# A change to a kernel

A Trainium2 kernel in Tile. Each change is traced through the code before it is run; then its result is given, and at the end why.

## The inputs

From the reference program:

~~~python
D_MODEL = 2048
BATCH = 1
SEQ = 512
DEPTH = 1
HEAD_DIM = 64
A_Q_HEADS = 12
A_KV_HEADS = 4
A_GROUP = A_Q_HEADS // A_KV_HEADS
WINDOW = 128
BLOCK = 128
B_HEADS = 12
C_HEADS = 4
C_HEAD_DIM = 128
MEM_TOKENS = 256
N_BRANCHES = 3
A_WIDTH = A_Q_HEADS * HEAD_DIM
A_KV_WIDTH = A_KV_HEADS * HEAD_DIM
B_WIDTH = B_HEADS * HEAD_DIM
C_WIDTH = C_HEADS * C_HEAD_DIM
EPS = 1e-6
NEG = -1e30
IN_SIZES = (A_WIDTH, A_KV_WIDTH, A_KV_WIDTH, A_WIDTH,
            B_WIDTH, B_WIDTH, B_WIDTH, B_WIDTH, B_HEADS,
            C_WIDTH, C_WIDTH,
            N_BRANCHES * D_MODEL)
IN_WIDTH = sum(IN_SIZES)
IN_OFFSETS = tuple(int(o) for o in np.cumsum(IN_SIZES)[:-1])
kernel_name = "hybrid_swa_fox_memory_gated_block"
_drawn_inputs = setup_inputs
def setup_inputs(seed: int = 0) -> dict:
    key = jax.random.key(seed)
    ks = jax.random.split(key, 20)
    f32 = jnp.float32
    nrm = lambda k, shape: jax.random.normal(k, shape, f32)
    return {
        "x": nrm(ks[0], (BATCH, SEQ, D_MODEL)),
        "mem": nrm(ks[1], (BATCH, MEM_TOKENS, D_MODEL)),
        "norm_gain": 1.0 + 0.02 * nrm(ks[2], (DEPTH, D_MODEL)),
        "mem_norm_gain": 1.0 + 0.02 * nrm(ks[3], (DEPTH, D_MODEL)),
        "w_in": nrm(ks[4], (DEPTH, D_MODEL, IN_WIDTH)) * D_MODEL ** -0.5,
        "b_forget": 3.0 + 0.5 * nrm(ks[5], (DEPTH, B_HEADS)),
        "q_gain_a": 1.0 + 0.02 * nrm(ks[6], (DEPTH, HEAD_DIM)),
        "k_gain_a": 1.0 + 0.02 * nrm(ks[7], (DEPTH, HEAD_DIM)),
        "sinks_a": 0.5 * nrm(ks[8], (DEPTH, A_Q_HEADS)),
        "q_gain_b": 1.0 + 0.02 * nrm(ks[9], (DEPTH, HEAD_DIM)),
        "k_gain_b": 1.0 + 0.02 * nrm(ks[10], (DEPTH, HEAD_DIM)),
        "q_gain_c": 1.0 + 0.02 * nrm(ks[11], (DEPTH, C_HEAD_DIM)),
        "k_gain_c": 1.0 + 0.02 * nrm(ks[12], (DEPTH, C_HEAD_DIM)),
        "w_mem_kv": nrm(ks[13], (DEPTH, D_MODEL, 2 * C_WIDTH)) * D_MODEL ** -0.5,
        "w_branch_a": nrm(ks[14], (DEPTH, A_WIDTH, D_MODEL)) * A_WIDTH ** -0.5,
        "w_branch_b": nrm(ks[15], (DEPTH, B_WIDTH, D_MODEL)) * B_WIDTH ** -0.5,
        "w_branch_c": nrm(ks[16], (DEPTH, C_WIDTH, D_MODEL)) * C_WIDTH ** -0.5,
        "w_out": nrm(ks[17], (DEPTH, D_MODEL, D_MODEL)) * D_MODEL ** -0.5,
    }
def setup_inputs(seed=0):
    import zlib
    import numpy as np
    out = dict(_drawn_inputs(seed))
    spreads = {}
    factors = {'norm_gain': 8.0,
     'mem_norm_gain': 8.0,
     'b_forget': 2.972,
     'q_gain_a': 8.0,
     'k_gain_a': 8.0,
     'sinks_a': 200.0,
     'q_gain_b': 8.0,
     'k_gain_b': 8.0,
     'q_gain_c': 8.0,
     'k_gain_c': 8.0}
    for name, (base, spread) in spreads.items():
        noise = np.random.default_rng([zlib.crc32(name.encode()), seed]).standard_normal(out[name].shape)
        drawn = base * np.exp(spread * noise) if base else spread * noise
        out[name] = __import__('jax').numpy.asarray(drawn.astype(out[name].dtype))
    for name, factor in factors.items():
        out[name] = (out[name] * factor).astype(out[name].dtype)
    return out
~~~

## The kernel

This version passes the check below. Parts that the changes do not touch are left out, as marked.

~~~python
import heapq
import itertools
from contextlib import ExitStack
import numpy as np
import concourse.bass as bass
import concourse.tile as tile
from concourse import mybir
from concourse._compat import with_exitstack
from concourse.masks import make_identity
F32 = mybir.dt.float32
F32R = mybir.dt.float32r
AF = mybir.ActivationFunctionType
# ... lines 13 to 15 left out
P = 128
D = 2048
S = 512
M = 256
KT = D // P
NT = S // P
EPS = 1e-6
NEG = -1e30
QA, KA, VA, ZA = 0, 768, 1024, 1280
QB, KB, VB, ZB, FB = 2048, 2816, 3584, 4352, 5120
QC, ZC, GATE = 5132, 5644, 6156
UK = 2
# ... lines 28 to 34 stand in the diff
@with_exitstack
def tile_hybrid_block(ctx, tc, xT, x, memT, mem, ng, mng, w_in, b_forget, gqa, gka, sinks, gqb, gkb, gqc, gkc,
                      w_mem, w_a, w_b, w_c, w_out, relm, out):
# ... lines 38 to 47 stand in the diff
    cp.tile([P, 96], F32, name="lead")
    ident = cp.tile([P, P], F32, name="ident")
# ... lines 50 to 57 stand in the diff
    mngt = cp.tile([P, KT], F32, name="mngt")
    ac.dma_start(out=ngt, in_=ng)
    gains = {}
    mhalf = cp.tile([P, 8], F32, name="mhalf")
    po.memset(mhalf, -0.5)
    ac.activation(relt[:, :8], mhalf, AF.Exp)
    def late_constants():
        sy.dma_start(out=mngt, in_=mng)
        sy.dma_start(out=bfor, in_=b_forget.partition_broadcast(P))
        sy.dma_start(out=nsink, in_=sinks.partition_broadcast(P))
        later(20, lambda: po.tensor_scalar(nsink, nsink, -1.0, None, op0=ALU.mult))
        sy.dma_start(out=relt, in_=relm)
# ... lines 70 to 85 left out
    ysd = {n: nc.dram_tensor(f"ys_{n}", (k * P, S), F32, kind="Internal").ap() for n, k in (("A", 6), ("B", 6), ("C", 4))}
    gdr = [nc.dram_tensor(f"gates_{i}", (S, D), F32, kind="Internal").ap() for i in range(3)]
    ytd = nc.dram_tensor("y_T", (D, S), F32, kind="Internal").ap()
    cnt = [0]
    agenda, seq = [], itertools.count()
    clock = [0.0]
    def at_slot(t, f):
        heapq.heappush(agenda, (t, next(seq), f))
    def later(dt, f):
        at_slot(clock[0] + dt, f)
    def tick():
        clock[0] += 0.5
        while agenda and agenda[0][0] <= clock[0]:
            heapq.heappop(agenda)[2]()
        for c in list(chains):
            c.advance()
    def flush():
        assert not chains
        while agenda:
            heapq.heappop(agenda)[2]()
    chains = []
    free = {"T": 2, "P": 2, "PT": 1, "Q": 3, "KH": 3, "KL": 2, "bias": 2, "cb": 2}
    def release(*names):
        for n in names:
            free[n] += 1
    class Chain:
        def __init__(self, base, steps):
            self.base = base
            self.steps = list(steps)
            chains.append(self)
        def advance(self):
            while self.steps and self.base + self.steps[0][0] <= clock[0]:
                o, takes, f = self.steps[0]
                if any(free[n] < takes.count(n) for n in takes):
                    self.base = clock[0] + 0.5 - o
                    return
                for n in takes:
                    free[n] -= 1
                self.steps.pop(0)
# ... lines 125 to 136 stand in the diff
                src = w[r0:r0 + 2 * P, c0:c0 + cn].rearrange("(k p) n -> p k n", p=P)
            else:
# ... lines 139 to 148 stand in the diff
            if cnt[0] < 2:
                low()
            else:
                later(0.5 + 0.5 * i, low)
            res.append((hi, lo, n))
        return res
    def psum_pj(name):
        return ps.tile([P, 512], F32, tag="pj", bufs=4, name=name)
# ... lines 157 to 169 stand in the diff
                name, segs, kind, act, evac, pre, u, nu, banks = self.units[j]
                if pre is not None and kind != "mem":
# ... lines 172 to 185 stand in the diff
            last = u == nu - 1
            if kind == "mem":
                work = [(2 * c + t, c, 0, t) for c in range(2) for t in range(2)]
            elif last:
                work = [(b, k, k, b) for b in range(4) for k in range(UK)]
            else:
                work = [(b, k, k, b) for k in range(UK) for b in range(4)]
# ... lines 193 to 197 left out
            fresh = set(banks) if u == 0 else set()
            seqs = []
            for b, w, k, t in work:
                hi, lo, n = ws[w]
# ... lines 202 to 211 left out
            done = 0
# ... lines 213 to 226 left out
    tokp = tok.__enter__()
    early = tc.tile_pool(name="early", bufs=1)
    earlyp = early.__enter__()
    acc = earlyp.tile([P, UK, S], F32, name="acc")
    def x_part(u, t, k):
        g = ngt[:, u * UK + k:u * UK + k + 1]
        ac.activation(ah[u][:, k, :], t[:, k, :], AF.Copy, scale=g)
        return lambda: ve.scalar_tensor_tensor(out=al[u][:, k, :], in0=t[:, k, :], scalar=g, in1=f32(ah[u][:, k, :]),
# ... lines 235 to 249 stand in the diff
            low()
            res.append((hi, lo, n))
        later(1, lambda: ac.activation(acc, t, AF.Square))
        return res
    def load_x(u):
        if u == 0:
            return
        t = earlyp.tile([P, UK, S], F32, tag="xraw", bufs=3, name=f"xraw{u}")
        sy.dma_start(out=t, in_=xT[u * UK * P:(u + 1) * UK * P, :].rearrange("(k p) n -> p k n", p=P))
# ... lines 259 to 287 left out
        def load(t, c):
            r = earlyp.tile([P, 1024], F32, tag="xtok", bufs=2, name=f"xt{t}{c}")
            sy.dma_start(out=r, in_=mem[t * P:(t + 1) * P, c * 1024:(c + 1) * 1024])
            later(10, lambda: ac.activation(r, r, AF.Square, accum_out=ss[:, t, c:c + 1]))
# ... lines 292 to 301 left out
    def normalise(t, nh, hd, name, wait, bare=None):
# ... lines 303 to 319 left out
        later(wait + 3, scale)
    toks = {}
    klt, kcnt = [], [0]
    def evac_qk(key, tag, n, hd, bufs, scale=rstd, nt=NT, after=None, wait=0.5):
        nh = n // hd
        state = {}
        def f(b, pb, c0=0):
            if after is not None:
                after(b, pb)
            if b == 0:
                state["t"] = tokp.tile([P, nt, n], F32, tag=tag, bufs=bufs, name=f"t_{key}")
            t = state["t"]
            if scale is None:
                ac.copy(t[:, b, :], pb[:, c0:c0 + n])
            else:
                ac.activation(t[:, b, :], pb[:, c0:c0 + n], AF.Copy, scale=scale[:, b:b + 1])
            normalise(t[:, b, :], nh, hd, f"{key}{b}", wait, b if scale is None else None)
            if b == nt - 1:
                toks[key] = t
        return f
    def evac_v(key, nh):
        state = {}
        def f(b, pb, c0=0):
            if b == 0:
                state["v"] = tokp.tile([P, NT, nh, P], F32R, tag="V", bufs=1, name=f"V_{key}")
            v = state["v"]
            n = nh * 64
            src = pb[:, c0:c0 + n].rearrange("p (h d) -> p h d", d=64)
            ac.activation(v[:, b, :, 0:64], src, AF.Copy, scale=rstd[:, b:b + 1])
            ve.scalar_tensor_tensor(out=v[:, b, :, 64:128], in0=src, scalar=rstd[:, b:b + 1],
                                    in1=f32(v[:, b, :, 0:64]), op0=ALU.mult, op1=ALU.subtract)
            if b == NT - 1:
                toks[key] = v
# ... lines 353 to 355 left out
        ve.scalar_tensor_tensor(out=fl[:, b, :], in0=pb[:, 384:396], scalar=rstd[:, b:b + 1], in1=bfor,
                                op0=ALU.mult, op1=ALU.add)
# ... lines 358 to 387 left out
        rows = earlyp.tile([12, S], F32, name="f_rows")
# ... lines 389 to 392 left out
        ve.tensor_tensor_scan(cr, rows, zero, 0.0, op0=ALU.add, op1=ALU.add)
        sy.dma_start(out=cdram, in_=cr)
# ... lines 395 to 404 left out
    at = Attn()
    def tbank(name):
        return ps.tile([P, 512], F32, tag="T", bufs=2, name=name)
    def sbank(name):
        return ps.tile([P, 512], F32, tag="S", bufs=2, name=name)
    def avbank(name):
        return ps.tile([P, 512], F32, tag="T", bufs=2, name=name)
# ... lines 412 to 433 left out
    def split(dst_hi, dst_lo, src):
        ac.copy(dst_hi, src)
        def low():
            ve.tensor_tensor(dst_lo, src, f32(dst_hi), op=ALU.subtract)
            release("T")
        later(0.5, low)
    def pv_out(av, dst, half, name):
        def copy():
            tmp = tokp.tile([P, 512], F32, tag="sc", bufs=2, name=name)
            ac.copy(tmp[0:64, :], av[64:128, :])
            later(1, lambda: add(tmp))
        def add(tmp):
            ve.tensor_tensor(dst, av[0:64, :], tmp[0:64, :], op=ALU.add)
            release("T")
        later(0.5, copy)
# ... lines 449 to 455 left out
    def head_B(h, kv):
# ... lines 457 to 475 left out
        def sb(i):
            n = (i + 1) * P
            bi = at.p.tile([P, S], F32, tag="bias", bufs=2, name=f"biB{h}_{i}")
# ... lines 479 to 482 left out
        def s2(g):
            p = s["p"]
            if g == 0:
                s["hi"] = at.p.tile([P, 1280], F32R, tag="PH", bufs=1, name=f"phB{h}")
                s["lo"] = at.p.tile([P, 1280], F32R, tag="PL", bufs=1, name=f"plB{h}")
# ... lines 488 to 495 left out
            split(s["hi"][:, o:o + n], s["lo"][:, o:o + n], tb[:, :n])
        def s3():
            q, kh, kl, v, hv, cb = kv()
            av = avbank(f"avB{h}")
            for j in range(NT):
                n = S - j * P
# ... lines 502 to 508 stand in the diff
        steps = [(o[2], ["bias"], lambda: sb(0)), (o[3], ["bias"], lambda: sb(1)), (o[4], ["P"], lambda: s1(0)),
                 (o[5], [], lambda: s1(1)), (o[6], ["bias"], lambda: sb(2)), (o[7], ["bias"], lambda: sb(3)),
                 (o[8], [], lambda: s1(2)), (o[9], [], lambda: (s1(3), done())),
                 (o[10], ["T", "PT"], lambda: s2(0)), (o[11], ["T"], lambda: s2(1)),
                 (o[12], ["T"], lambda: (s2(2), release("P"))), (o[13], ["T"], lambda: (s3(), release("PT")))]
        return steps
    slopes = np.exp2((np.float32(-8.0) * np.arange(1, 13, dtype=np.float32) / np.float32(12)).astype(np.float32)).astype(np.float32)
    def head_A(h, kv):
        s = {}
        def s1(pr):
            q, kh, kl, v, hv = kv()
            if pr == 0:
                bi = s["bi"] = at.p.tile([P, S], F32, tag="bias", bufs=2, name=f"biA{h}")
                po.tensor_scalar(bi[:, :256], relt, -float(slopes[h]), None, op0=ALU.mult)
                p = at.p.tile([P, 1280], F32, tag="P", bufs=2, name=f"pA{h}")
# ... lines 524 to 526 left out
            bi, den, pv = s["bi"], s["den"], s["p"]
# ... lines 528 to 539 left out
        def s2(g):
            pv = s["p"]
            if g == 0:
                s["hi"] = at.p.tile([P, 1280], F32R, tag="PH", bufs=1, name=f"phA{h}")
                s["lo"] = at.p.tile([P, 1280], F32R, tag="PL", bufs=1, name=f"plA{h}")
# ... lines 545 to 553 left out
            split(s["hi"][:, o:o + c], s["lo"][:, o:o + c], tb[:, :c])
        def s3():
            q, kh, kl, v, hv = kv()
            av = avbank(f"avA{h}")
            for j in (0, 2, 1, 3):
                n = 256 if j < 3 else 128
# ... lines 560 to 566 stand in the diff
        return [(o[2], ["P", "bias"], lambda: s1(0)), (o[3], [], lambda: (s1(1), done())), (o[4], ["T", "PT"], lambda: s2(0)),
                (o[5], ["T"], lambda: (s2(1), release("P"))), (o[6], ["T"], lambda: (s3(), release("PT")))]
    def head_C(h, kv):
        s = {}
        def s1(pr):
            qh, ql, kh, kl, vh, vl = kv()
            if pr == 0:
                p = at.p.tile([P, 1280], F32, tag="P", bufs=2, name=f"pC{h}")
# ... lines 575 to 586 left out
            for i in (2 * pr, 2 * pr + 1):
                later(0.5, lambda i=i: ac.activation(pv[:, i, :], sb[:, i % 2, :], AF.Exp, bias=nm[:, i % 2:i % 2 + 1],
                                                     scale=1.0, accum_out=den[:, i:i + 1]))
                later(2, lambda i=i: scaled(pv[:, i, :], den, i))
        def s2(j):
            pv = s["p"]
            if j == 0:
                s["hi"] = at.p.tile([P, 1280], F32R, tag="PH", bufs=1, name=f"phC{h}")
                s["lo"] = at.p.tile([P, 1280], F32R, tag="PL", bufs=1, name=f"plC{h}")
# ... lines 596 to 599 left out
        def s3():
            qh, ql, kh, kl, vh, vl = kv()
            av = avbank(f"avC{h}")
            c = slice(h * P, (h + 1) * P)
            n = 0
            for j in range(2):
                ph, pl = s["hi"][:, j * S:(j + 1) * S], s["lo"][:, j * S:(j + 1) * S]
# ... lines 607 to 613 stand in the diff
                    sy.dma_start(out=ysd["C"][h * P:(h + 1) * P, :], in_=y)
                later(1, mul)
            else:
                later(1, lambda: ac.copy(y, av))
            later(1, lambda: release("T"))
        def done():
# ... lines 620 to 625 left out
        for base, steps in zip(bases, heads, strict=True):
            Chain(t0 + base, steps)
    def heads_B(part):
        cache = {}
        def prep(pr, which):
            if which == "q":
                cb = at.p.tile([P, 2, S], F32, tag="cb", bufs=2, name=f"cb{part}{pr}")
# ... lines 633 to 636 left out
            src = toks[f"{which}B{part}"]
# ... lines 638 to 693 left out
    def two(f, g, split_at):
        def e(b, pb):
            f(b, pb, 0)
            g(b, pb, split_at)
        return e
    def b_chunks(part):
        c = part * 384
        st.add(f"qB{part}", [(w_in, QB + c, 384)], "tok", act_x, KT,
               evac_qk(f"qB{part}", "tq", 384, 64, 2, **({} if part else {"scale": None, "wait": 12})),
               None if part else load_x)
        segs = [(w_in, KB + c, 384)] + ([] if part else [(w_in, FB, 12)])
# ... lines 705 to 710 left out
    for part in range(2):
# ... lines 712 to 723 left out
        sy.dma_start(out=tv, in_=memT[u * UK * P:(u + 1) * UK * P, :].rearrange("(k p) n -> p k n", p=P))
# ... lines 725 to 737 left out
    ev_mk = evac_qk("mk", "tk", 512, 128, 1, scale=mrstd, nt=2, wait=3)
# ... lines 739 to 748 left out
        ve.scalar_tensor_tensor(out=v[:, 1, t, :], in0=pb, scalar=mrstd[:, t:t + 1], in1=f32(v[:, 0, t, :]),
                                op0=ALU.mult, op1=ALU.subtract)
# ... lines 751 to 753 left out
    zorder = (("B", 0), ("B", 2), ("B", 4), ("C", 0), ("A", 0), ("A", 2), ("A", 4), ("C", 2))
    zcol = {"A": ZA, "B": ZB, "C": ZC}
    ahead = {("C", 0)}
    def evac_z(c):
        state, fin, mul = {}, [], []
# ... lines 759 to 767 stand in the diff
            if e == 0:
                return
            if not pre:
                later(0.5, lambda: ve.tensor_tensor(y, y, z, op=ALU.mult))
            fin.append(lambda: ac.activation(z, y if pre else z, AF.Sigmoid))
            def last():
                ve.tensor_tensor(y, y, z, op=ALU.mult)
                if not pre:
                    sy.dma_start(out=ysd[br][i * P:(i + 2) * P, :].rearrange("(k p) n -> p k n", p=P), in_=y)
            mul.append(last)
            if b == 3:
                later(1, lambda: [g() for g in fin])
                later(4, mul[0])
                later(5, mul[1])
        return f
    def add_z(c):
        segs = [(w_in, zcol[br] + i * P, 2 * P) for br, i in zorder[2 * c:2 * c + 2]]
# ... lines 785 to 791 left out
    n_pm = len(st.units)
    for c in range(2, 4):
        add_z(c)
    n_p5 = len(st.units)
    gp = []
    NP = KT // 2
# ... lines 798 to 919 stand in the diff
                for h in range(2):
                    sy.dma_start(out=result(h, t), in_=seeds[tiles_of(t)[h], c:c + 1024].rearrange("p (a n) -> p a n", a=2))
                    seen.update({(h, t, 0), (h, t, 1)})
        def ev(m, t, o):
# ... lines 924 to 949 stand in the diff
            def fin():
                for h, r in enumerate((r0, r1)):
                    ac.activation(r, r, AF.Sigmoid)
# ... lines 953 to 961 stand in the diff
    n_gates = len(late.units)
# ... lines 963 to 979 stand in the diff
            self.cg, self.bi, self.p, self.banks, self.g = cg, bi, p, banks, g
# ... lines 981 to 999 stand in the diff
            first, last = self.p == 0, self.p == npair - 1
            if first:
                for b in range(4):
                    tag = "pj" if ucnt[0] % 2 == 0 else ("T", "T", "S", "S")[b]
                    self.banks[b] = ps.tile([P, 512], F32, tag=tag, bufs=4 if tag == "pj" else 2, name=f"u{br}{self.cg}_{b}")
                self.banks["tag"] = "pj" if ucnt[0] % 2 == 0 else "T"
                ucnt[0] += 1
            count = [0]
# ... lines 1008 to 1022 stand in the diff
            ve.tensor_tensor(g, o, g, op=ALU.mult)
# ... lines 1024 to 1029 stand in the diff
            banks = []
            for j in range(2):
                bank = ps.tile([P, 512], F32, tag=tag, bufs=4 if tag == "pj" else 2, name=f"yt{u}_{j}")
                for b in range(4):
# ... lines 1034 to 1044 stand in the diff
    for cg in range(4):
        for bi, (br, w, npair, gi, base) in enumerate(BR):
            banks, g = {}, {}
            for p in range(npair):
                late.units.append(Branch(cg, bi, p, banks, g))
    n_branch = len(late.units)
    def outputs(cpair):
        c = cpair * 1024
        cols = slice(c, c + 1024)
# ... lines 1054 to 1062 stand in the diff
        for k in range(lo, hi):
            st.run(k)
    manual = tc.manual_schedule(engines={mybir.EngineType.PE, mybir.EngineType.DVE, mybir.EngineType.Activation, mybir.EngineType.Pool})
    manual.__enter__()
    wz = earlyp.tile([P, S], F32R, name="wz")
    ve.memset(rstdb, 0.0)
    ve.tensor_copy(wz, rstdb)
    wb = tbank("warm_up")
    for _ in range(5):
# ... lines 1072 to 1080 left out
    atp = tc.tile_pool(name="at", bufs=1)
    at.p = atp.__enter__()
    for e in range(2):
        kt = at.p.tile([P, S], F32R, name=f"kl{e}", tag=f"kl{e}")
        po.memset(f32(kt[64:128, :]), 0.0)
        klt.append(kt)
    plan(BASES_B[0], heads_B(0))
    run(n_p1, n_p2)
    plan(BASES_B[1], heads_B(1))
    run(n_p2, n_p3)
# ... lines 1091 to 1109 stand in the diff
_NAMES = ["xT", "x", "memT", "mem", "ng", "mng", "w_in", "b_forget", "gqa", "gka", "sinks", "gqb", "gkb", "gqc", "gkc",
          "w_mem", "w_a", "w_b", "w_c", "w_out", "relm"]
def kernel(**inputs):
    import concourse.bacc as bacc
# ... lines 1114 to 1119 left out
    vals = {
        "xT": xi.T, "x": xi, "memT": mi.T, "mem": mi,
        "ng": layer("norm_gain").reshape(KT, P).T, "mng": layer("mem_norm_gain").reshape(KT, P).T,
        "w_in": layer("w_in"), "b_forget": layer("b_forget").reshape(1, 12), "sinks": layer("sinks_a").reshape(1, 12),
        "gqa": layer("q_gain_a").reshape(64, 1), "gka": layer("k_gain_a").reshape(64, 1),
        "gqb": layer("q_gain_b").reshape(64, 1), "gkb": layer("k_gain_b").reshape(64, 1),
        "gqc": layer("q_gain_c").reshape(128, 1), "gkc": layer("k_gain_c").reshape(128, 1),
# ... lines 1127 to 1133 stand in the diff
        arrays[f"in_{n}_dram"] = a
        args[n] = nc.dram_tensor(f"in_{n}_dram", a.shape, mybir.dt.from_np(a.dtype), kind="ExternalInput").ap()
    out = nc.dram_tensor("out_0_dram", (S, D), F32, kind="ExternalOutput").ap()
    with tile.TileContext(nc) as tc:
        tile_hybrid_block(tc, *[args[n] for n in _NAMES], out)
    r = run_bass_kernel_spmd(nc, [arrays], core_ids=[0])
    return r.results[0]["out_0_dram"].reshape(1, S, D)
~~~

## The check

Each version is built for the chip and then run in the instruction-level simulator with its race detector on. The run must end, and the outputs must be finite and agree with the reference within bounds. A version can fail by a data race, a semaphore race, a deadlock, NaN or inf, wrong values, a read of memory that it has not written, or a refusal by the build. The simulator fills memory that was never written with NaN and refuses most reads of bytes that still belong to an earlier tile. Tile gives a tile its slot at its first write; tiles of one tag take their slots in the order in which the code first writes them, while other ready work may be reordered; a deadlock over slots is found when the kernel is built.

## Change 1, to the kernel above

~~~diff
--- before.py
+++ after.py
@@ -28,7 +28,7 @@
 BOFF = (0, 512, 1024, 896)
 BASES_B = ((15, 24, 35.5, 46, 54, 70.5), (15, 24, 34.5, 47, 58, 71.5))
 BASES_A = (12, 19, 23.5, 37.5, 43, 48.5, 52, 69.5, 73.5, 78.5, 83, 89)
-BASES_C = (12, 22, 38, 48)
+BASES_C = (12, 19, 26, 33)
 STEPS_B = (-11, -8, -4, -2, 0, 1, 1.5, 2.5, 3, 5, 12, 12.5, 14, 15.5)
 STEPS_A = (-6, -5, 0, -1.5, 6.5, 8, 11)
 STEPS_C = (-7, -5, 0.5, 1, 6.5, 8, 11)
@@ -38,10 +38,8 @@
     nc = tc.nc
     ve, ac, po, pe, sy = nc.vector, nc.scalar, nc.gpsimd, nc.tensor, nc.sync
     cp = ctx.enter_context(tc.tile_pool(name="cp", bufs=1))
-    ypp = tc.tile_pool(name="yp", bufs=1)
-    yp = ypp.__enter__()
-    wpp = tc.tile_pool(name="wp", bufs=2)
-    wp = wpp.__enter__()
+    yp = ctx.enter_context(tc.tile_pool(name="yp", bufs=1))
+    wp = ctx.enter_context(tc.tile_pool(name="wp", bufs=2))
     ps = ctx.enter_context(tc.tile_pool(name="ps", bufs=1, space=PSUM))
     def f32(ap):
         return ap.bitcast(F32)
@@ -50,8 +48,11 @@
     make_identity(nc, ident)
     ah = [cp.tile([P, UK, S], F32R, name=f"ah{i}", tag=f"ah{i}") for i in range(KT // UK)]
     al = [cp.tile([P, UK, S], F32R, name=f"al{i}", tag=f"al{i}") for i in range(KT // UK)]
-    ys = {"B": yp.tile([P, 6, S], F32, name="ysB"), "A": yp.tile([P, 6, S], F32, name="ysA"),
-          "C": yp.tile([P, 4, S], F32, name="ysC")}
+    def y_pair(n, name):
+        return yp.tile([P, 2, S], F32, tag=f"ys{n}", name=name)
+    ys = {br: [y_pair(n + i, f"ys{br}{i}") for i in range(k)] for br, n, k in (("B", 0, 3), ("A", 3, 3), ("C", 6, 2))}
+    def ysv(br, i):
+        return ys[br][i // 2][:, i % 2, :]
     rstdb = cp.tile([P, S], F32, name="rstdb")
     relt = cp.tile([P, 256], F32, name="relt")
     ngt = cp.tile([P, KT], F32, name="ngt")
@@ -125,12 +126,11 @@
                 f()
             if not self.steps:
                 chains.remove(self)
+    def w_tile(which, dtype=F32R):
+        return wp.tile([P, 2, 512], dtype, tag=f"w{which}", name=f"w{which}{cnt[0]}")
     def weights(r0, segs, rows):
         cnt[0] += 1
-        if not rows and cnt[0] % 2:
-            raw = at.p.tile([P, 2, 512], F32, tag="cb", bufs=2, name=f"raw{cnt[0]}")
-        else:
-            raw = wp.tile([P, 2, 512], F32, tag="raw", name=f"raw{cnt[0]}")
+        raw = w_tile("a", F32)
         n = 0
         for w, c0, cn in segs:
             if rows:
@@ -139,10 +139,12 @@
                 src = w[r0:r0 + P, c0:c0 + 2 * cn].rearrange("p (k n) -> p k n", n=cn)
             sy.dma_start(out=raw[:, :, n:n + cn], in_=src)
             n += cn
+        return raw, n
+    def w_split(raw, n):
+        h, l = w_tile("b"), w_tile("c")
         res = []
         for i in range(2):
-            hi = wp.tile([P, 512], F32R, tag="whi", bufs=4, name=f"whi{cnt[0]}_{i}")
-            lo = wp.tile([P, 512], F32R, tag="wlo", bufs=4, name=f"wlo{cnt[0]}_{i}")
+            hi, lo = h[:, i, :], l[:, i, :]
             ac.copy(hi[:, :n], raw[:, i, :n])
             def low(i=i, hi=hi, lo=lo):
                 ve.tensor_sub(lo[:, :n], raw[:, i, :n], f32(hi[:, :n]))
@@ -157,13 +159,19 @@
     class Stream:
         def __init__(self):
             self.units = []
+            self.fetched = 0
             self.next_load = 0
-            self.loaded = {}
+            self.raw, self.loaded = {}, {}
         def add(self, name, segs, kind, act, nkt, evac, pre=None):
             banks = {}
             nu = nkt if kind == "mem" else nkt // UK
             for u in range(nu):
                 self.units.append((name, segs, kind, act, evac, pre, u, nu, banks))
+        def fetch(self, i):
+            while self.fetched <= min(i, len(self.units) - 1):
+                name, segs, kind, act, evac, pre, u, nu, banks = self.units[self.fetched]
+                self.raw[self.fetched] = weights(u * P if kind == "mem" else u * UK * P, segs, kind != "mem")
+                self.fetched += 1
         def load(self, i):
             while self.next_load <= min(i, len(self.units) - 1):
                 j = self.next_load
@@ -172,14 +180,17 @@
                     pre(u)
                 if j == 0:
                     self.loaded[j] = first_unit(segs)
-                elif kind == "mem":
-                    self.loaded[j] = weights(u * P, segs, False)
-                    pre(u)
+                    self.fetched = 1
                 else:
-                    self.loaded[j] = weights(u * UK * P, segs, True)
+                    self.fetch(j)
+                    self.loaded[j] = w_split(*self.raw.pop(j))
+                    if kind == "mem":
+                        pre(u)
                 self.next_load += 1
         def run(self, i):
             self.load(i + 1)
+            if i >= 8:
+                self.fetch(i + 2)
             name, segs, kind, act, evac, pre, u, nu, banks = self.units[i]
             ws = self.loaded.pop(i)
             xh, xl = act(u)
@@ -235,15 +246,14 @@
                                                op0=ALU.mult, op1=ALU.subtract)
     def first_unit(segs):
         (w, c0, n), = segs
-        raw = wp.tile([P, 2, 512], F32, tag="raw", name="raw0")
+        raw, h, l = w_tile("a", F32), w_tile("b"), w_tile("c")
         t = earlyp.tile([P, UK, S], F32, tag="xraw", bufs=3, name="xraw0")
         res = []
         for k in range(UK):
             sy.dma_start(out=t[:, k, :], in_=xT[k * P:(k + 1) * P, :])
             sy.dma_start(out=raw[:, k, :n], in_=w[k * P:(k + 1) * P, c0:c0 + n])
         for k in range(UK):
-            hi = wp.tile([P, 512], F32R, tag="whi", bufs=4, name=f"whi0_{k}")
-            lo = wp.tile([P, 512], F32R, tag="wlo", bufs=4, name=f"wlo0_{k}")
+            hi, lo = h[:, k, :], l[:, k, :]
             low = x_part(0, t, k)
             ve.tensor_copy(hi[:, :n], raw[:, k, :n])
             ve.tensor_sub(lo[:, :n], raw[:, k, :n], f32(hi[:, :n]))
@@ -502,7 +512,7 @@
                 for w, t in enumerate((s["hi"], s["lo"])):
                     pe.matmul(av[:, j * P:], v[:, j, hv, :], t[:, BOFF[j]:BOFF[j] + n],
                               start=(j == 0 and w == 0), stop=(j == NT - 1 and w == 1))
-            pv_out(av, ys["B"][(h % 2) * 64:(h % 2) * 64 + 64, h // 2, :], h % 2, f"avsB{h}")
+            pv_out(av, ysv("B", h // 2)[(h % 2) * 64:(h % 2) * 64 + 64, :], h % 2, f"avsB{h}")
         def done():
             release("Q", "KH", "KL", *(["cb"] if h % 2 else []))
         o = STEPS_B
@@ -560,7 +570,7 @@
                 for w, t in enumerate((s["hi"], s["lo"])):
                     pe.matmul(av[:, j * P:j * P + n], v[:, j, hv, :], t[:, j * 256:j * 256 + n],
                               start=(j == 0 and w == 0), stop=(j == 3 and w == 1))
-            pv_out(av, ys["A"][(h % 2) * 64:(h % 2) * 64 + 64, h // 2, :], h % 2, f"avsA{h}")
+            pv_out(av, ysv("A", h // 2)[(h % 2) * 64:(h % 2) * 64 + 64, :], h % 2, f"avsA{h}")
         def done():
             release("Q", "bias", *(["KH", "KL"] if h % 3 == 2 else []))
         o = STEPS_A
@@ -607,7 +617,7 @@
                 for a, m in ((vh[:, j, c], ph), (vh[:, j, c], pl), (vl[:, j, c], ph)):
                     pe.matmul(av, a, m, start=(n == 0), stop=(n == 5))
                     n += 1
-            y = ys["C"][:, h, :]
+            y = ysv("C", h)
             if ("C", h - h % 2) in ahead:
                 def mul():
                     ve.tensor_tensor(y, av, y, op=ALU.mult)
@@ -759,9 +769,10 @@
         def f(b, pb):
             br, i = zorder[2 * c + b // 2]
             e = b % 2
-            y = ys[br][:, i:i + 2, :]
+            y = ys[br][i // 2]
             if e == 0:
-                state[b] = at.p.tile([P, 2, S], F32, tag="cb", bufs=2, name=f"z{br}{i}")
+                state[b] = (at.p.tile([P, 2, S], F32, tag="cb", bufs=2, name=f"z{br}{i}") if c < 3
+                            else y_pair(b // 2, f"z{br}{i}"))
             z = state[b - e]
             pre = (br, i) in ahead
             ve.tensor_tensor(y[:, e, :] if pre else z[:, e, :], pb, rstdb, op=ALU.mult)
@@ -798,122 +809,147 @@
     b_hi, b_lo = {}, {}
     a_hi, a_lo = {}, {}
     FIRST = (("M4", 2, 1), ("M7", 1, 2), ("M1", 0, 3))
-    SECOND = (("M3", 0, 2), ("M2", 3, 1), ("M5", 2, 3), ("M6", 1, 0))
+    SECOND = (("M2", 3, 1), ("M3", 0, 2), ("M6", 1, 0), ("M5", 2, 3))
     GOES = {"M1": ((0, 0, 1), (1, 1, 1)), "M4": ((0, 0, 1), (1, 0, 1)), "M7": ((0, 0, 1),), "M2": ((1, 0, 1), (1, 1, -1)),
-            "M3": ((0, 1, 1), (1, 1, 1)), "M5": ((0, 0, 1), (0, 1, -1)), "M6": ((1, 1, 1),)}
+            "M3": ((0, 1, 1), (1, 1, 1)), "M5": ((0, 0, -1), (0, 1, 1)), "M6": ((1, 1, 1),)}
     def tiles_of(t):
         return slice(t * P, (t + 1) * P), slice(2 * P + t * P, 2 * P + (t + 1) * P)
-    def source(u, dram, norm, name):
-        xs = gp[0].tile([P, 2, S], F32, tag="xs", bufs=2, name=f"xs{name}{u}")
+    ring = {"xs": 0, "R": 0}
+    def xs_tile(name):
+        ring["xs"] += 1
+        return y_pair(3 + ring["xs"] % 2, f"{name}_{ring['xs']}")
+    def r_tile(name):
+        ring["R"] += 1
+        return y_pair((0, 1, 2, 6)[ring["R"] % 4], f"{name}_{ring['R']}")
+    def source(u, dram, name):
+        xs = xs_tile(name)
         sy.dma_start(out=xs, in_=dram[u * 2 * P:(u + 1) * 2 * P, :].rearrange("(k p) n -> p k n", p=P))
-        if norm:
-            for k in range(2):
-                ve.scalar_tensor_tensor(out=xs[:, k, :], in0=xs[:, k, :], scalar=ngt[:, 2 * u + k:2 * u + k + 1],
-                                        in1=rstdb, op0=ALU.mult, op1=ALU.mult)
         return xs
+    def blocks(xs):
+        return xs.rearrange("p k (t n) -> p (k t) n", t=2)
+    def parts(hi, lo, src, dt=0.5):
+        ac.copy(hi, src)
+        later(dt, lambda: ve.tensor_tensor(lo, src, f32(hi), op=ALU.subtract))
+    def b_tiles(u, name):
+        b_hi[u] = gp[0].tile([P, 3, 256], F32R, tag=f"bh{u}", name=f"bh{name}{u}")
+        b_lo[u] = gp[0].tile([P, 3, 256], F32R, tag=f"bl{u}", name=f"bl{name}{u}")
+        return b_hi[u], b_lo[u]
+    def a_tiles(u, name):
+        a_hi[u] = cp.tile([P, 4, 256], F32R, tag=f"ah{u}", name=f"ch{name}{u}")
+        a_lo[u] = cp.tile([P, 4, 256], F32R, tag=f"al{u}", name=f"cl{name}{u}")
+        return a_hi[u], a_lo[u]
     def combine_first(u, xs, name):
-        po.tensor_tensor(xs[:, :, 0:256], xs[:, :, 0:256], xs[:, 1:2, 256:512].to_broadcast([P, 2, 256]), op=ALU.subtract)
-        h = gp[0].tile([P, 3, 256], F32R, tag=f"bh{u}", name=f"bh{name}{u}")
-        l = gp[0].tile([P, 3, 256], F32R, tag=f"bl{u}", name=f"bl{name}{u}")
-        s1 = xs[:, 1, :].rearrange("p (k n) -> p k n", k=2)
-        ac.copy(h[:, 1:3, :], s1)
-        ac.copy(h[:, 0, :], xs[:, 0, 0:256])
-        ve.tensor_tensor(l[:, 1:3, :], s1, f32(h[:, 1:3, :]), op=ALU.subtract)
-        ve.tensor_tensor(l[:, 0, :], xs[:, 0, 0:256], f32(h[:, 0, :]), op=ALU.subtract)
-        b_hi[u], b_lo[u] = h, l
+        b = blocks(xs)
+        h, l = b_tiles(u, name)
+        parts(h[:, 2, :], l[:, 2, :], b[:, 3, :])
+        po.tensor_tensor(b[:, 0:3:2, :], b[:, 0:3:2, :], b[:, 3:4, :].to_broadcast([P, 2, 256]), op=ALU.subtract)
+        later(0.5, lambda: parts(h[:, 0:2, :], l[:, 0:2, :], b[:, 0:3:2, :]))
     def combine_second(u, xs, name):
-        po.tensor_tensor(xs[:, 1, :], xs[:, 0, :], xs[:, 1, :], op=ALU.subtract)
-        po.tensor_tensor(xs[:, 0, 256:512], xs[:, 0, 256:512], xs[:, 0, 0:256], op=ALU.subtract)
-        h = cp.tile([P, 4, 256], F32R, tag=f"ah{u}", name=f"sh{name}{u}")
-        l = cp.tile([P, 4, 256], F32R, tag=f"al{u}", name=f"sl{name}{u}")
-        s = xs.rearrange("p k (t n) -> p (k t) n", t=2)
-        ac.copy(h, s)
-        ve.tensor_tensor(l, s, f32(h), op=ALU.subtract)
-        a_hi[u], a_lo[u] = h, l
+        b = blocks(xs)
+        h, l = a_tiles(u, name)
+        po.tensor_tensor(b[:, 3, :], b[:, 1, :], b[:, 3, :], op=ALU.subtract)
+        po.tensor_tensor(b[:, 1:3, :], b[:, 1:3, :], b[:, 0:1, :].to_broadcast([P, 2, 256]), op=ALU.subtract)
+        later(1, lambda: parts(h, l, b, 1))
+    def combine_both(u, xs, name):
+        b = blocks(xs)
+        bh, bl = b_tiles(u, name)
+        h, l = a_tiles(u, name)
+        def one():
+            po.tensor_tensor(b[:, 0:3, :], b[:, 0:3, :], b[:, 3:4, :].to_broadcast([P, 3, 256]), op=ALU.subtract)
+        def two():
+            parts(bh[:, 0:2, :], bl[:, 0:2, :], b[:, 0:3:2, :])
+            parts(h[:, 3, :], l[:, 3, :], b[:, 1, :])
+        def three():
+            po.tensor_tensor(b[:, 1:3, :], b[:, 1:3, :], b[:, 0:1, :].to_broadcast([P, 2, 256]), op=ALU.subtract)
+        parts(h[:, 0, :], l[:, 0, :], b[:, 0, :])
+        parts(bh[:, 2, :], bl[:, 2, :], b[:, 3, :])
+        later(0.5, one)
+        later(2, two)
+        later(2.5, three)
+        later(3.5, lambda: parts(h[:, 1:3, :], l[:, 1:3, :], b[:, 1:3, :]))
     class Late:
         def __init__(self):
             self.units = []
-            self.loaded = 0
-            self.ready = 0
-        def load(self, i):
-            while self.loaded <= min(i, len(self.units) - 1):
-                self.units[self.loaded].load()
-                self.loaded += 1
-        def prepare(self, i):
-            while self.ready <= min(i, len(self.units) - 1):
-                self.units[self.ready].prepare()
-                self.ready += 1
+            self.done = {"load": 0, "sums": 0, "split": 0}
+        def step(self, what, i):
+            while self.done[what] <= min(i, len(self.units) - 1):
+                getattr(self.units[self.done[what]], what)()
+                self.done[what] += 1
         def run(self, lo, hi):
             for i in range(lo, hi):
-                self.load(i + 2)
-                self.prepare(i + 1)
+                self.step("load", i + 3)
+                self.step("sums", i + 2)
+                self.step("split", i + 1)
                 self.units[i].run()
     late = Late()
     wcnt = [0]
     def raw_tile():
         wcnt[0] += 1
         return gp[0].tile([P, 4, 512], F32, tag="raw", bufs=3, name=f"rawl{wcnt[0]}")
-    def w_parts(raw, a, n):
-        hi = gp[0].tile([P, 4, 512], F32R, tag="wh", bufs=2, name=f"whl{wcnt[0]}")
-        lo = gp[0].tile([P, 4, 512], F32R, tag="wl", bufs=2, name=f"wll{wcnt[0]}")
-        ac.copy(hi[:, a:a + n, :], raw[:, a:a + n, :])
-        def low():
-            ve.tensor_tensor(lo[:, a:a + n, :], raw[:, a:a + n, :], f32(hi[:, a:a + n, :]), op=ALU.subtract)
-        if late.ready == 0:
-            low()
-        else:
-            later(1, low)
-        return hi, lo
+    def halves():
+        n = wcnt[0]
+        return ((w_tile("a"), w_tile("c")), (w_tile("b"), gp[0].tile([P, 2, 512], F32R, tag="wd", bufs=2, name=f"wd{n}")))
     def mm(count, *args, **kw):
         pe.matmul(*args, **kw)
         count[0] += 1
         if count[0] % 3 == 0:
             tick()
     class Product:
-        def __init__(self, w, c, u, second, banks, done, pre=None):
-            self.w, self.c, self.u, self.second, self.banks, self.done, self.pre = w, c, u, second, banks, done, pre
+        def __init__(self, dram, c, u, second, banks, done, pre=None):
+            self.dram, self.c, self.u, self.second, self.banks, self.done, self.pre = dram, c, u, second, banks, done, pre
         def load(self):
-            w, c, k = self.w, self.c, 2 * self.u * P
-            self.raw = raw = raw_tile()
+            w, c, k = self.dram, self.c, 2 * self.u * P
             if self.pre is not None:
                 self.pre(self.u)
+            self.raw = raw = raw_tile()
             if self.second:
                 sy.dma_start(out=raw[:, 1:3, :], in_=w[k:k + P, c:c + 1024].rearrange("p (a n) -> p a n", a=2))
                 sy.dma_start(out=raw[:, 3, :], in_=w[k + P:k + 2 * P, c + 512:c + 1024])
-                po.tensor_tensor(raw[:, 0:3:2, :], raw[:, 1:3, :], raw[:, 2:4, :], op=ALU.add)
             else:
                 sy.dma_start(out=raw[:, 0:3:2, :], in_=w[k + P:k + 2 * P, c:c + 1024].rearrange("p (a n) -> p a n", a=2))
                 sy.dma_start(out=raw[:, 1, :], in_=w[k:k + P, c:c + 512])
-        def prepare(self):
+        def sums(self):
             raw = self.raw
-            if not self.second:
+            if self.second:
+                po.tensor_tensor(raw[:, 0:3:2, :], raw[:, 1:3, :], raw[:, 2:4, :], op=ALU.add)
+            else:
                 ve.tensor_tensor(raw[:, 3, :], raw[:, 1, :], raw[:, 2, :], op=ALU.subtract)
                 po.tensor_tensor(raw[:, 1:3, :], raw[:, 1:3, :], raw[:, 0:1, :].to_broadcast([P, 2, 512]), op=ALU.add)
-            self.hi, self.lo = w_parts(raw, *((0, 4) if self.second else (1, 3)))
+        def split(self):
+            self.w = {}
+            order = SECOND if self.second else FIRST
+            for n, (hi, lo) in enumerate(halves()):
+                some = [wa for m, xa, wa in order[2 * n:2 * n + 2]]
+                step = some[-1] - some[0]
+                src = self.raw[:, some[0]:some[-1] + 1:step or 1, :]
+                k = len(some)
+                ac.copy(hi[:, :k, :], src)
+                later(0.5 + 0.5 * n, lambda hi=hi, lo=lo, src=src, k=k: ve.tensor_tensor(
+                    lo[:, :k, :], src, f32(hi[:, :k, :]), op=ALU.subtract))
+                for i, wa in enumerate(some):
+                    self.w[wa] = (hi[:, i, :], lo[:, i, :])
         def run(self):
             u = self.u
             xh, xl = (a_hi[u], a_lo[u]) if self.second else (b_hi[u], b_lo[u])
             count = [0]
-            for t in range(2):
-                for n, (m, xa, wa) in enumerate(SECOND if self.second else FIRST):
+            for m, xa, wa in (SECOND if self.second else FIRST):
+                hi, lo = self.w[wa]
+                for t in range(2):
                     if u == 0:
-                        if self.second:
-                            tag = "pj" if t == 0 else ("S", "S", "T", "T")[n]
-                        else:
-                            tag = "pj" if t == 0 or n == 0 else "S"
+                        tag = {"M2": "T", "M1": "S", "M5": "S"}.get(m, "pj")
                         self.banks[m, t] = ps.tile([P, 512], F32, tag=tag, bufs=4 if tag == "pj" else 2,
                                                    name=f"{m}_{wcnt[0]}_{t}")
                     o = self.banks[m, t]
                     c = slice(t * P, (t + 1) * P)
-                    for i, (x, w) in enumerate(((xh, self.hi), (xh, self.lo), (xl, self.hi))):
-                        mm(count, o, x[:, xa, c], w[:, wa, :], start=(u == 0 and i == 0), stop=(u == NP - 1 and i == 2))
+                    for i, (x, w) in enumerate(((xh, hi), (xl, hi), (xh, lo))):
+                        mm(count, o, x[:, xa, c], w, start=(u == 0 and i == 0), stop=(u == NP - 1 and i == 2))
                     if u == NP - 1:
                         self.done(m, t, o)
-    def strassen(w, c, pre_first, pre_second, finish, swap=False, seeds=None):
+    def strassen(w, c, pre_first, finish, swap=False, seeds=None):
         R, seen = {}, set()
         def result(h, t):
             if (h, t) not in R:
-                R[h, t] = gp[0].tile([P, 2, 512], F32, tag="R", bufs=4, name=f"R{wcnt[0]}_{h}{t}")
+                R[h, t] = r_tile("R")
             return R[h, t]
         def seed():
             for t in range(2):
@@ -924,26 +960,38 @@
             for h, col, sign in GOES[m]:
                 r = result(h, t)[:, col, :]
                 if (h, t, col) not in seen:
-                    assert sign > 0
                     seen.add((h, t, col))
-                    ac.copy(r, o)
-                elif sign > 0:
-                    ve.tensor_tensor(r, o, r, op=ALU.add)
+                    if sign > 0:
+                        ac.copy(r, o)
+                    else:
+                        ac.activation(r, o, AF.Copy, scale=-1.0)
                 else:
-                    ve.tensor_tensor(r, r, o, op=ALU.subtract)
-            if m == ("M1" if swap else "M6"):
+                    ve.tensor_tensor(r, r, o, op=ALU.add if sign > 0 else ALU.subtract)
+            if m == ("M1" if swap else "M5"):
                 finish(t, R[0, t], R[1, t])
         first, second = {}, {}
         for g in ((True, False) if swap else (False, True)):
             for u in range(NP):
-                pre = pre_second if g else pre_first
+                pre = None if g else pre_first
                 if seeds is not None and u == 4 and not g:
-                    pre = lambda u, f=pre: ((f(u) if f is not None else None), seed())
+                    def pre(u, f=pre):
+                        if f is not None:
+                            f(u)
+                        seed()
                 late.units.append(Product(w, c, u, g, second if g else first, ev, pre))
-    def pre_x(combine):
-        def f(u):
-            combine(u, source(u, xT, True, combine.__name__[8]), "x")
-        return f
+    def plan_x():
+        def one(u):
+            xs = source(u, xT, "x")
+            def norm():
+                for k in range(2):
+                    ve.scalar_tensor_tensor(out=xs[:, k, :], in0=xs[:, k, :], scalar=ngt[:, 2 * u + k:2 * u + k + 1],
+                                            in1=rstdb, op0=ALU.mult, op1=ALU.mult)
+            later(3.5, norm)
+            later(4.5, lambda: combine_both(u, xs, "x"))
+        for u in range(NP):
+            later(3.5 * u, lambda u=u: one(u))
+        for dt, what, i in ((4, "load", 0), (5, "load", 1), (7, "load", 2), (8, "sums", 0), (10, "sums", 1)):
+            later(dt, lambda what=what, i=i: late.step(what, i))
     def gates(gi, cpair):
         c = cpair * 1024
         def finish(t, r0, r1):
@@ -953,9 +1001,7 @@
                     rows = tiles_of(t)[h]
                     ac.dma_start(out=gdr[gi][rows, c:c + 1024].rearrange("p (a n) -> p a n", a=2), in_=r)
             later(1.5, fin)
-        fresh = not late.units
-        strassen(w_in, GATE + gi * D + c, pre_x(combine_first) if fresh else None,
-                 pre_x(combine_second) if fresh else None, finish, swap=len(late.units) == 10 * NP)
+        strassen(w_in, GATE + gi * D + c, None, finish, swap=len(late.units) == 10 * NP)
     for gi in (1, 0, 2):
         for cpair in range(2):
             gates(gi, cpair)
@@ -963,17 +1009,20 @@
     BR = (("B", w_b, 3, 1, 0), ("A", w_a, 3, 0, 3), ("C", w_c, 2, 2, 6))
     y_split = {}
     y_acc = {}
-    def split_ys():
+    def plan_ys():
+        def one(br, p, q):
+            xs = source(p, ysd[br], f"y{br}")
+            def two():
+                h = cp.tile([P, UK, S], F32R, tag=f"ah{q}", name=f"ysh{q}")
+                l = cp.tile([P, UK, S], F32R, tag=f"al{q}", name=f"ysl{q}")
+                parts(h, l, xs, 1)
+                y_split[q] = (h, l)
+            later(3, two)
+        n = 0
         for br, w, npair, gi, base in BR:
             for p in range(npair):
-                def one(br=br, p=p, q=base + p):
-                    xs = source(p, ysd[br], False, f"y{br}")
-                    h = cp.tile([P, UK, S], F32R, tag=f"ah{q}", name=f"ysh{q}")
-                    l = cp.tile([P, UK, S], F32R, tag=f"al{q}", name=f"ysl{q}")
-                    ac.copy(h, xs)
-                    later(1, lambda: ve.tensor_tensor(l, xs, f32(h), op=ALU.subtract))
-                    y_split[q] = (h, l)
-                yield one
+                later(2.5 * n, lambda br=br, p=p, q=base + p: one(br, p, q))
+                n += 1
     ucnt = [0]
     class Branch:
         def __init__(self, cg, bi, p, banks, g):
@@ -981,19 +1030,21 @@
         def load(self):
             br, w, npair, gi, base = BR[self.bi]
             self.raw = raw_tile()
-            sy.dma_start(out=self.raw[:, 0:2, :], in_=w[self.p * 2 * P:(self.p + 1) * 2 * P, self.cg * 512:(self.cg + 1) * 512]
+            sy.dma_start(out=self.raw[:, 0:2, :],
+                         in_=w[self.p * 2 * P:(self.p + 1) * 2 * P, self.cg * 512:(self.cg + 1) * 512]
                          .rearrange("(k p) n -> p k n", p=P))
-        def gate(self):
+        def sums(self):
+            pass
+        def split(self):
             br, w, npair, gi, base = BR[self.bi]
+            (self.hi, self.lo), _ = halves()
+            parts(self.hi, self.lo, self.raw[:, 0:2, :], 1)
             if self.p == 0:
                 for i in range(2):
-                    t = gp[0].tile([P, 2, 512], F32, tag="R", bufs=4, name=f"g{br}{self.cg}_{i}")
+                    t = r_tile(f"g{br}")
                     sy.dma_start(out=t, in_=gdr[gi][i * 2 * P:(i + 1) * 2 * P, self.cg * 512:(self.cg + 1) * 512]
                                  .rearrange("(b p) n -> p b n", p=P))
                     self.g[2 * i], self.g[2 * i + 1] = t[:, 0, :], t[:, 1, :]
-        def prepare(self):
-            self.hi, self.lo = w_parts(self.raw, 0, 2)
-            self.gate()
         def run(self):
             br, w, npair, gi, base = BR[self.bi]
             xh, xl = y_split[base + self.p]
@@ -1008,15 +1059,19 @@
             for b in range(4):
                 c = slice(b * P, (b + 1) * P)
                 for k in range(2):
-                    for i, (x, wt) in enumerate(((xh, self.hi), (xh, self.lo), (xl, self.hi))):
+                    for i, (x, wt) in enumerate(((xh, self.hi), (xl, self.hi), (xh, self.lo))):
                         mm(count, self.banks[b], x[:, k, c], wt[:, k, :], start=(first and k == 0 and i == 0),
                            stop=(last and k == 1 and i == 2))
                 if last:
                     self.evac(b)
+            if self.cg == 3 and last and self.bi < 2:
+                plan_y(self.bi)
         def evac(self, b):
             o, g = self.banks[b], self.g[b]
             if self.bi == 0:
-                y_acc[b] = gp[0].tile([P, 512], F32, tag="y", bufs=4, name=f"y{self.cg}{b}")
+                if b % 2 == 0:
+                    y_acc["t"] = y_pair(5 + b, f"y{self.cg}{b}")
+                y_acc[b] = y_acc["t"][:, b % 2, :]
                 ve.tensor_tensor(y_acc[b], o, g, op=ALU.mult)
                 return
             y = y_acc[b]
@@ -1024,6 +1079,12 @@
             (ve if self.bi == 2 else po).tensor_tensor(y, y, g, op=ALU.add)
             if self.bi == 2 and b == 3:
                 flip(self.cg, dict(y_acc), self.banks["tag"])
+    def plan_y(part):
+        def one(u):
+            xs = source(u, ytd, "t")
+            later(2.5, lambda: combine_second(u, xs, "y"))
+        for n in range(3):
+            later(2.5 * n, lambda u=3 * part + n: one(u))
     def flip(cg, y, tag):
         def pair(q):
             u = 2 * cg + q
@@ -1034,11 +1095,14 @@
                     pe.transpose(bank[:, b * P:(b + 1) * P], y[b][:, (2 * q + j) * P:(2 * q + j + 1) * P], ident)
                 banks.append(bank)
             def out():
-                xs = gp[0].tile([P, 2, S], F32, tag="xs", bufs=2, name=f"yT{u}")
+                xs = xs_tile(f"yT{u}")
                 for j in range(2):
                     ac.copy(xs[:, j, :], banks[j])
+                if cg == 3:
+                    combine_both(u, xs, "y")
+                    return
                 sy.dma_start(out=ytd[u * 2 * P:(u + 1) * 2 * P, :].rearrange("(k p) n -> p k n", p=P), in_=xs)
-                combine_first(u, xs, "y")
+                later(2, lambda: combine_first(u, xs, "y"))
             later(0.5, out)
         later(1.5, lambda: pair(0))
         later(4, lambda: pair(1))
@@ -1054,9 +1118,7 @@
         def finish(t, r0, r1):
             for h, r in enumerate((r0, r1)):
                 (ac if h else sy).dma_start(out=out[tiles_of(t)[h], cols].rearrange("p (a n) -> p a n", a=2), in_=r)
-        def pre(u):
-            combine_second(u, source(u, ytd, False, "t"), "y")
-        strassen(w_out, c, pre if cpair == 0 else None, None, finish, seeds=x)
+        strassen(w_out, c, None, finish, seeds=x)
     for cpair in range(2):
         outputs(cpair)
     def run(lo, hi):
@@ -1091,19 +1153,20 @@
     plan(BASES_A, heads_A())
     run(n_p3, n_pm)
     plan(BASES_C, heads_C())
-    run(n_pm, n_p5)
-    flush()
+    k = n_pm
+    while k < n_p5 and (chains or k < n_pm + 10):
+        run(k, k + 1)
+        k += 1
+    run(k, min(k + 1, n_p5))
+    k = min(k + 1, n_p5)
     atp.__exit__(None, None, None)
     tok.__exit__(None, None, None)
-    wpp.__exit__(None, None, None)
-    ypp.__exit__(None, None, None)
     with tc.tile_pool(name="gp", bufs=1) as pool:
         gp.append(pool)
-        late.load(2)
-        late.prepare(0)
+        plan_x()
+        run(k, n_p5)
         late.run(0, n_gates - 8)
-        for n, one in enumerate(split_ys()):
-            later(3 * n, one)
+        plan_ys()
         late.run(n_gates - 8, len(late.units))
         flush()
         manual.__exit__(None, None, None)
@@ -1127,7 +1190,7 @@
         "w_mem": layer("w_mem_kv"), "w_a": layer("w_branch_a"), "w_b": layer("w_branch_b"), "w_c": layer("w_branch_c"),
         "w_out": layer("w_out"), "relm": relm,
     }
-    nc = bacc.Bacc("TRN2", target_bir_lowering=False, num_devices=1)
+    nc = bacc.Bacc("TRN2", target_bir_lowering=False, num_devices=1, dynamic_dma_scratch_size=1024)
     arrays, args = {}, {}
     for n in _NAMES:
         a = np.ascontiguousarray(vals[n])
~~~

### Trace

1. Hunks in order.
 - BASES_C: closer starts for the four C heads.
 - `yp`, `wp`: now held by `ctx`, so they live to the end.
 - `ys`: eight [P,2,S] tiles, tags ys0..ys7 (B 0-2, A 3-5, C 6-7), bufs 1. `ysv` picks a row.
 - `w_tile`: tags wa, wb, wc in `wp`, bufs 2. `weights` only fetches and `w_split` splits.
 - `Stream`: gains `fetch`, `raw`, `fetched`.
 - `first_unit`, `head_B/A/C`: use the new tiles. `evac_z` for c == 3 takes z from ys0/ys1.
 - Products: SECOND reordered, M5 signs turned, rings over ys tags, `parts`, `combine_first/second/both`, `Late.step` with three phases, `halves`, PSUM tags by product name.
 - `strassen`: -1 copy for a first negative term, finish on M5.
 - `plan_x`, `plan_ys`, `plan_y`: work planned through `later`. `flip` writes ring tiles and calls `combine_both` for cg 3.
 - Bottom: `at` and `tok` closed before the last units run; `plan_x` starts there.
 - Bacc: `dynamic_dma_scratch_size=1024`.

2. Space. Does the last phase grow? `wp` was raw 2×4 + whi 4×2 + wlo 4×2 = 24 KiB and is now 3 tags × 2 × 4 = 24 KiB. `yp` stays 8 × 4 = 32 KiB. `gp` holds raw 3×8 = 24, bh and bl 8×3 each = 48, wd 2×4 = 8, so 80 KiB. It formerly also held wh/wl 32, R 16, xs 8 and y 8. With `wp` and `yp` beside it the sum is 136 against the former 136 KiB for raw 24, bh/bl 48, wh/wl 32, R 16, xs 8, y 8. No growth shows. The early phase keeps the same `wp` and `yp` sizes.

3. PSUM banks. FIRST: M4 and M7 take pj (four tiles, bufs 4), M1 takes S (two). SECOND: M3 and M6 take pj, M2 takes T, M5 takes S. That is at most the 4+2+2 slots already defined. Each product has its own bank per t, so the `start` flags of two groups never share one.

4. Tag reuse at `plan_x`. The xs ring gives ys4, ys3, ys4, ... These are A pairs 1 and 0, multiplied by z in c == 2 units, n_pm to n_pm+7. The loop runs `k < n_pm + 10` at least and then one more unit, so at least three c == 3 units of ticks pass before `plan_x`. R tiles use ys1, ys2, ys6, ys0, first written at the end of a product group, after the c == 3 z tiles on ys0/ys1 are done. y accumulators use ys5 and ys7, whose branch rows are stored by then. No clash shows.

5. Slot cycle in the xs ring? `one(u)` is emitted at 3.5u, and source u+2 at 3.5u+7. The last read of tile u is emitted at 3.5u + 4.5 + 3.5 + 0.5 = 3.5u+8.5, after the DMA of u+2. That DMA is on `sy`, which is not among the manually ordered engines, and simply waits. The first compute that needs it is `norm` at 3.5u+10.5, behind the last read of u. No cycle closes.

6. Tags ah{u}/al{u}: the remaining c == 3 units still read `ah[u]` up to u = 7 while `combine_both(u)` writes new tiles there at 3.5u+4.5 or later: for u = 7 at 29. The ticks per Stream unit stand in lines left out, but at the late rate of three matmuls a tick a 24-matmul unit takes 4, so unit u=7 ends by 20. No stream unit reads these copies.

7. Signs. Old `combine_second`: b3 = b1-b3, b2 = b0-b2, b1 = b1-b0. New: b3 = b1-b3, b1 = b1-b0, b2 = b2-b0. Only block 2 turns its sign, M5 is (2,3), and GOES M5 turns both signs. In result (0,0), swapped or not, each first arrival is copied with its sign, a negative one through `scale=-1.0`. M5 being last in SECOND agrees with `finish`. These close.

8. `combine_both`, intended algebra: `one` makes b0-b3, b1-b3, b2-b3. `two` splits b0, b2 into bh/bl and b1 into h[3]/l[3]. `three` then makes b1-b0 and b2-b0 in place. On exact values this matches FIRST's and SECOND's operands. Does the emission order keep it?

9. Times, with T the clock at the call, a multiple of 0.5. Pushed in this order:
 - low of h[0] at T+0.5
 - low of bh[2] at T+0.5
 - `later(0.5, one)`
 - `later(2, two)` at T+2
 - `later(2.5, three)` at T+2.5
 - last split at T+3.5

 At T+0.5 the heap key `(t, next(seq), f)` puts both lows before `one`, so l[0] reads unmodified b0. That pair closes.

10. At clock T+2, `two` runs. `parts(bh[:, 0:2, :], bl[:, 0:2, :], b[:, 0:3:2, :])` emits the hi copy at once and pushes its subtraction with default `dt=0.5`, hence T+2.5. The h[3]/l[3] split does likewise. Their sequence numbers are drawn now, after the one of `three`. At the next tick (`clock[0] += 0.5`) the heap holds `three` and the two lows, all at exactly T+2.5, halves being exact in floating point. The lower number wins: `three` comes first.

11. Is the tie real for x? `combine_both` is called from `later(4.5, ...)` inside `one(u)`, itself from `later(3.5 * u, ...)`. All are halves and all run inside `tick`, whose loop pops entries as they fall due. The flush at the end, where times might pass unevenly, is not used for these. So it holds for each u from 0 to 7.

12. Effect. `three` is `po.tensor_tensor(b[:, 1:3, :], ... subtract)` in place on blocks 1 and 2. The lows, written after it in the code, depend on it by Tile's read-after-write tracking and read the new bytes. So bl[:, 1] = (b2-b0) - hi(b2-b3), not the rounding rest, and l[:, 3] = (b1-b0) - hi(b1-b3). No race arises: the order is enforced, and is the wrong one. bl[:, 0] is right, since b0 is untouched by `three`.

13. In the product, `(xh, hi), (xl, hi), (xh, lo)` sums to about (b2-b0)·w for M7 and (b1-b0)·w for M2, in place of (b2-b3)·w and (b1-b3)·w. The difference, b3-b0, is as large as the normalised x itself. M7 goes to result (0,0), and M2 to (1,0) and (1,1), so all gates but part of the sheet are wrong by order one before the sigmoid. Everything stays finite. The same tie can occur for y through `flip` with cg == 3.

14. Other new pieces. `combine_first` pushes the low of block 3 at 0.5, and its Pool op leaves block 3 alone. `combine_second` copies after both Pool ops. `halves` gives wa/wc and wb/wd, each with two slots for split(i+1) against run(i). ScalarE with PSUM input and `scale=-1.0` is legal: the Trainium skill has ScalarE read PSUM and take an immediate scale. Pool ops touch SBUF only, as the skill's PSUM page requires.

15. Forecast. No space, slot or bank fault shows in the printed lines. The tie at T+2.5 is certain on every schedule, since it is settled while the instructions are emitted. The build and the run should finish, with finite outputs that disagree with the reference through corrupted gates.

Verdict before the run: it gives wrong values (chance of passing: 4 in 100).

### Result

The version read memory that it had not written, or went out of bounds.

~~~text
RuntimeError: Attempt to read data for sbuf tensor wc127_7101 (id: 874) accessed memory that's potentially conflicting with
  - wc126_6933 (line 130, id: 847)
~~~

## Trying a fix

The message concerns reads of `wc127_7101` (id 874) on bytes of `wc126_6933` (id 847), made at line 130, the `wp.tile` in `w_tile`. Tag `wc` has two slots and `halves` keeps the final `cnt[0]`, so the reader is likely the first late unit's `lo`. The first pass of the new `Late.run` emits `split` for units 0 and 1, then runs unit 0 at once. `Product.split` only queues each subtraction with `later(0.5 + 0.5 * n, ...)`; `mm` ticks after its third matmul, and that third one already reads `lo`. The removed `if late.ready == 0: low()` had covered this start. Unit 0 needs its lows emitted inside its split; splitting earlier would hold stream weight slots. Steps 10 to 12 show a second ordering slip in `combine_both`, also mended: `three` must follow both T+2.5 lows.

~~~diff
--- before.py
+++ after.py
@@ -866,5 +866,5 @@
         later(0.5, one)
         later(2, two)
-        later(2.5, three)
+        later(3, three)
         later(3.5, lambda: parts(h[:, 1:3, :], l[:, 1:3, :], b[:, 1:3, :]))
     class Late:
@@ -925,6 +925,10 @@
                 k = len(some)
                 ac.copy(hi[:, :k, :], src)
-                later(0.5 + 0.5 * n, lambda hi=hi, lo=lo, src=src, k=k: ve.tensor_tensor(
-                    lo[:, :k, :], src, f32(hi[:, :k, :]), op=ALU.subtract))
+                def low(hi=hi, lo=lo, src=src, k=k):
+                    ve.tensor_tensor(lo[:, :k, :], src, f32(hi[:, :k, :]), op=ALU.subtract)
+                if late.done["split"] == 0:
+                    low()
+                else:
+                    later(0.5 + 0.5 * n, low)
                 for i, wa in enumerate(some):
                     self.w[wa] = (hi[:, i, :], lo[:, i, :])
~~~

`done["split"]` is still 0 during unit 0's split, so both lows precede its matmuls; unit 1's lows fall due within unit 0's six ticks. Moving `three` to T+3 puts it after the T+2.5 lows and before the T+3.5 split. No tile or byte is added. The remaining risk is lead time: `bl[7]` is complete 31.5 after `plan_x`, so the stream tail must last at least 9.5, which depends on omitted tick lines. Slot waits among the shared rings could also surface. Passing is more likely than not. Chance of passing: 77 in 100.

The patched version passed the check.

The run confirms that both patched places together pass; it was not on a chip, and tested neither hunk alone. The patch cures: unit 0's lows are now emitted before their reader. It gives up only their spacing over ticks. "Unit 0 needs its lows emitted inside its split" is too strong: `late.step("split", 0)` queued before the last stream unit is another place. The figure of 9.5 follows from printed offsets; that the stream tail lasts so long rested on left-out lines. The move of `three` touches no `wc` tile, so of the two hunks only the one in `split` can have removed the reported read.

## Why change 1 failed

By the check, most reads of bytes that still belong to an earlier tile are refused, so every low part has to be written before the first matmul that reads it. Before the change, `late.prepare(0)` split unit 0 ahead of the loop, and `low()` ran at once while `late.ready == 0`. A chip would also multiply by the earlier tile's stale low weights, by the emitted order; the size of the error is not run.

The second slip has its own rule, from the heap key `(t, next(seq), f)`: at equal times the entry queued first comes out first. An in-place step therefore needs a later time than a subtraction that is queued after it and still reads the old bytes.

The trace in hindsight. Step 14 closed `halves` with "each with two slots for split(i+1) against run(i)". It counted slots and assumed that every split had been fully written before its run, without trying i=0. The removed `late.prepare(0)` and `if late.ready == 0: low()` showed that the case had needed care; no step followed that removal.

Step 15's "The build and the run should finish" is false for the run: `plan_x`, `Late.run`, `split` and `mm` are printed and show the read of `lo` before its write.

The tie of steps 10 to 13 holds by the printed heap key, and its recount stands, but the run stopped before its wrong values could show, and no run tested it alone. The patched version does not have it: `later(3, three)` comes after the lows at T+2.5 and before the split at T+3.5.

To carry over. Where a change defers the write of an operand by a tick count or drops the priming call before a pipelined loop, emit the first trip by hand and check that the deferred write comes out before the first instruction that reads it.
